# A change to a kernel

A Trainium2 kernel in Tile. Each change is traced through the code before it is run; then its result is given, and at the end why.

## The inputs

From the reference program:

~~~python
D_MODEL = 2048
BATCH = 1
SEQ = 256
DEPTH = 1
D_MLSTM = D_MODEL // 2
N_MLSTM_HEADS = 4
DV_HEAD = D_MLSTM // N_MLSTM_HEADS
DQK_HEAD = DV_HEAD // 2
D_QK = N_MLSTM_HEADS * DQK_HEAD
MLSTM_CHUNK = 128
CONV_WIDTH = 4
D_GMLP = D_MODEL - D_MLSTM
N_GMLP_GROUPS = 8
GMLP_GROUP = D_GMLP // N_GMLP_GROUPS
SPATIAL_CHUNK = 128
D_FF = 5632
N_SUBLAYERS = 3
N_MOD = 3
EPS = 1e-6
D_IN = 2 * D_QK + 2 * D_MLSTM + 2 * N_MLSTM_HEADS + 2 * D_GMLP
SPLITS = tuple(np.cumsum([D_QK, D_QK, D_MLSTM, D_MLSTM, N_MLSTM_HEADS, N_MLSTM_HEADS, D_GMLP])[:].tolist())
kernel_name = "hymba_style_mlstm_gmlp_macaron_adaln"
_first_inputs = setup_inputs
_narrow_inputs = setup_inputs
~~~

The reference program's inputs, by name, type and shape:

~~~text
x: float32 [1, 256, 2048]
c: float32 [1, 2048]
w_ada: float32 [1, 2048, 18432]
b_ada: float32 [1, 18432]
g_pre: float32 [1, 3, 2048]
g_post: float32 [1, 3, 2048]
w_ff_gate: float32 [1, 2, 2048, 5632]
w_ff_up: float32 [1, 2, 2048, 5632]
w_ff_down: float32 [1, 2, 5632, 2048]
w_in: float32 [1, 2048, 5128]
conv_w: float32 [1, 4, 1024]
conv_b: float32 [1, 1024]
b_igate: float32 [1, 4]
b_fgate: float32 [1, 4]
g_mhnorm: float32 [1, 4, 256]
gmlp_ln_g: float32 [1, 1024]
gmlp_ln_b: float32 [1, 1024]
w_spatial: float32 [1, 8, 128, 128]
b_spatial: float32 [1, 8, 128]
w_out: float32 [1, 2048, 2048]
~~~

## The kernel

This version passes the check below.

~~~python
from contextlib import ExitStack
import concourse.bass as bass
import concourse.tile as tile
from concourse import mybir
from concourse.masks import make_identity
from concourse._compat import with_exitstack
F32 = mybir.dt.float32
F32R = mybir.dt.float32r
AF = mybir.ActivationFunctionType
ALU = mybir.AluOpType
AX = mybir.AxisListType
P = 128
D = 2048
S = 256
NT = S // P
NK = D // P
FF = 5632
FB = 512
NBLK = FF // FB
EPS = 1e-6
H = 4
DV = 256
DM = 1024
BIG = 1.0e30
Q0, K0, V0, O0, G0, U0, GV0 = 0, 512, 1024, 2048, 3072, 3080, 4104
@with_exitstack
def tile_layer(
    ctx: ExitStack,
    tc: tile.TileContext,
    x, c, w_ada, b_ada, g_pre, g_post, w_ff_gate, w_ff_up, w_ff_down, w_in,
    conv_w, conv_b, b_igate, b_fgate, g_mhnorm, gmlp_ln_g, gmlp_ln_b,
    w_spatial, b_spatial, w_out, out,
):
    nc = tc.nc
    x, out, c = x[0], out[0], c[0]
    w_ada, b_ada, g_pre, g_post = w_ada[0], b_ada[0], g_pre[0], g_post[0]
    w_ff_gate, w_ff_up, w_ff_down = w_ff_gate[0], w_ff_up[0], w_ff_down[0]
    w_in, w_out, conv_w, conv_b = w_in[0], w_out[0], conv_w[0], conv_b[0]
    b_igate, b_fgate, g_mhnorm = b_igate[0], b_fgate[0], g_mhnorm[0]
    gmlp_ln_g, gmlp_ln_b = gmlp_ln_g[0], gmlp_ln_b[0]
    w_spatial, b_spatial = w_spatial[0], b_spatial[0]
    hpool = ctx.enter_context(tc.tile_pool(name="hpool", bufs=1))
    NW = 4
    wsp = ctx.enter_context(tc.tile_pool(name="wsp", bufs=NW))
    big = ctx.enter_context(tc.tile_pool(name="big", bufs=1))
    rawp = ctx.enter_context(tc.tile_pool(name="rawp", bufs=8))
    tp = ctx.enter_context(tc.tile_pool(name="tp", bufs=6))
    adap = ctx.enter_context(tc.tile_pool(name="adap", bufs=2))
    bigv = ctx.enter_context(tc.tile_pool(name="bigv", bufs=1))
    cpool = ctx.enter_context(tc.tile_pool(name="cpool", bufs=1))
    sm = ctx.enter_context(tc.tile_pool(name="sm", bufs=2))
    psp = ctx.enter_context(tc.tile_pool(name="psp", bufs=8, space=bass.MemoryType.PSUM))
    uid = [0]
    def nm(s):
        uid[0] += 1
        return f"{s}_{uid[0]}"
    def ps():
        return psp.tile([P, 512], F32, tag="ps", name=nm("ps"))
    def t2(shape=(P, 512), dtype=F32):
        return tp.tile(list(shape), dtype, tag="t2", name=nm("t2"))
    def small(shape, tag):
        return sm.tile(list(shape), F32, tag=tag, name=nm(tag))
    free_slots = list(range(9))
    VSLOT = 4
    class Half:
        def __init__(self, t):
            self.t = xt[:, t, :]
        def free(self):
            pass
    class Slot:
        def __init__(self, shape, dtype=F32):
            self.i = free_slots.pop(0)
            pool = bigv if self.i == VSLOT else big
            self.t = pool.tile(list(shape), dtype, tag=f"s{self.i}", name=nm("big"))
        def free(self):
            free_slots.append(self.i)
    ident = cpool.tile([P, P], F32, name="ident")
    make_identity(nc, ident)
    ones = cpool.tile([P, P], F32, name="ones")
    nc.gpsimd.memset(ones, 1.0)
    onesr = cpool.tile([P, P], F32R, name="onesr")
    nc.scalar.copy(onesr, ones)
    nhalf = cpool.tile([P, 8], F32, name="nhalf")
    nc.gpsimd.memset(nhalf, -0.5)
    xt = cpool.tile([P, NT, D], F32, name="xt")
    v2r, v1r = t2((64, P)), t2((P, P))
    nc.sync.dma_start(xt[:, 0, :], x[0:P, :])
    nc.sync.dma_start(v2r[0:16], c.rearrange("(k p) -> k p", p=P))
    nc.sync.dma_start(xt[:, 1, :], x[P:2 * P, :])
    nc.sync.dma_start(v2r[16:64], g_pre.rearrange("j (k p) -> (j k) p", p=P))
    nc.sync.dma_start(v1r, b_ada[0:P * P].rearrange("(k p) -> k p", p=P))
    v1 = cpool.tile([P, P], F32, name="v1")
    v2 = cpool.tile([P, 64], F32, name="v2")
    v3 = cpool.tile([P, 48], F32, name="v3")
    cs = cpool.tile([P, NK], F32, name="cs")
    pt = ps()
    nc.tensor.transpose(pt[:, 0:64], v2r, ident[0:64, 0:64])
    nc.scalar.activation(cs, pt[:, 0:16], AF.Silu)
    nc.vector.tensor_copy(v2, pt[:, 0:64])
    pt = ps()
    nc.tensor.transpose(pt[:, 0:P], v1r, ident)
    nc.vector.tensor_copy(v1, pt[:, 0:P])
    hh = hpool.tile([P, NK, S], F32R, name="hh")
    hl = hpool.tile([P, NK, S], F32R, name="hl")
    am = cpool.tile([P, 3, NK], F32, name="am")
    bm = cpool.tile([P, 3, NK], F32, name="bm")
    gg = [None]
    last_split = [None]
    floor = [None, None]
    last_update = [None]
    def behind(ins, other):
        if other is not None:
            tc.add_manual_dep(ins.ins, other.ins.name, mybir.DependencyInfo(
                mybir.DependencyClass.NoSync, mybir.DependencyReason.DATA), reason="order")
    def ada_sums(runs, n):
        acc = adap.tile([P, 2, 512], F32, tag="acc", name=nm("acc"))
        nk = 512 // n
        for k0 in range(0, NK, nk):
            raw = rawp.tile([P, nk, 2, n], F32, tag="raw", name=nm("raw"))
            if runs[1] == runs[0] + n:
                nc.sync.dma_start(
                    raw.rearrange("p k r n -> p k (r n)"),
                    w_ada[k0 * P:(k0 + nk) * P, runs[0]:runs[0] + 2 * n].rearrange("(k p) n -> p k n", p=P))
            else:
                for r in range(2):
                    nc.sync.dma_start(
                        raw[:, :, r, :], w_ada[k0 * P:(k0 + nk) * P, runs[r]:runs[r] + n].rearrange(
                            "(k p) n -> p k n", p=P))
            yield acc
            for j in range(nk):
                k = k0 + j
                a = acc[:, :, 0:n]
                if k == 0:
                    ins = nc.vector.tensor_scalar(a, raw[:, j, :, :], cs[:, 0:1], None, op0=ALU.mult)
                else:
                    ins = nc.vector.scalar_tensor_tensor(
                        a, raw[:, j, :, :], cs[:, k:k + 1], a, op0=ALU.mult, op1=ALU.add)
                if j == 0:
                    behind(ins, last_split[0])
    def ada_cols(a, r, c0, n):
        sub, kind = r // 3, r % 3
        m0, m = c0 // P, n // P
        pa = ps()
        for i in range(m):
            nc.tensor.transpose(pa[:, i * P:(i + 1) * P], a[:, i * P:(i + 1) * P], ident)
        bias = v1[:, r * NK + m0:r * NK + m0 + m]
        dst = (bm if kind == 0 else am)[:, sub, m0:m0 + m]
        nc.vector.tensor_reduce(out=dst, in_=pa[:, 0:n].rearrange("p (m k) -> p m k", k=P), axis=AX.X, op=ALU.add)
        if kind == 0:
            nc.vector.tensor_tensor(out=dst, in0=dst, in1=bias, op=ALU.add)
        else:
            nc.vector.scalar_tensor_tensor(dst, dst, 1.0, bias, op0=ALU.add, op1=ALU.add)
            gp = v2[:, 16 + sub * NK + m0:16 + sub * NK + m0 + m]
            nc.vector.tensor_tensor(out=dst, in0=dst, in1=gp, op=ALU.mult)
    def ada_row(a, sub, c0):
        if gg[0] is None:
            gg[0] = Slot((P, D))
        br = t2((1, 512))
        nc.sync.dma_start(br, b_ada[(3 * sub + 2) * D + c0:(3 * sub + 2) * D + c0 + 512].unsqueeze(0))
        gpb = t2()
        nc.sync.dma_start(gpb, g_post[sub, c0:c0 + 512].partition_broadcast(P))
        nc.vector.tensor_tensor(out=a[0:1, :], in0=a[0:1, :], in1=br, op=ALU.add)
        ah, al = t2(dtype=F32R), t2(dtype=F32R)
        split_act(ah, al, a)
        yield
        pa = ps()
        nc.tensor.matmul(pa, onesr, ah, start=True, stop=False)
        nc.tensor.matmul(pa, onesr, al, start=False, stop=True)
        nc.vector.scalar_tensor_tensor(
            gg[0].t[:, c0:c0 + 512], pa, 0.5 if sub != 1 else 1.0, gpb, op0=ALU.mult, op1=ALU.mult)
        yield
    def ada_unit(r, half):
        c0 = half * 1024
        for acc in ada_sums((r * D + c0, r * D + c0 + 512), 512):
            yield
        for i in range(2):
            if r % 3 == 2:
                pending.append(ada_row(acc[:, i, :], r // 3, c0 + i * 512))
            else:
                later(ada_cols, acc[:, i, :], r, c0 + i * 512, 512)
    class Side:
        def __init__(self, units, n_main):
            self.gens = [ada_unit(r, half) for r, half in units]
            self.rate = 8.0 * len(units) / max(1, n_main)
            self.credit = 0.0
        def step(self):
            self.credit += self.rate
            while self.credit >= 1.0 and self.gens:
                self.credit -= 1.0
                self._one()
        def _one(self):
            while self.gens:
                try:
                    next(self.gens[0])
                    return
                except StopIteration:
                    self.gens.pop(0)
        def drain(self):
            while self.gens:
                self._one()
            flush()
    side = [None]
    pending = []
    def later(fn, *args):
        def one():
            fn(*args)
            yield
        pending.append(one())
    def pump():
        while pending:
            g = pending.pop(0)
            try:
                next(g)
            except StopIteration:
                continue
            pending.insert(0, g)
            return
    def flush():
        while pending:
            pump()
    FULL = [(0, 4, 0), (4, 4, 4), (8, 4, 8), (12, 4, 12)]
    def load_w(src, k0, c0, w):
        raw = rawp.tile([P, 2, 512], F32, tag="raw", name=nm("raw"))
        nc.sync.dma_start(
            raw[:, :, 0:w], src[k0 * P:(k0 + 2) * P, c0:c0 + w].rearrange("(k p) n -> p k n", p=P))
        return raw
    def split_w(rawv, slot, w):
        if slot is None:
            wh = wsp.tile([P, 2, 512], F32R, tag="wh", name=nm("wh"))
            wl = wsp.tile([P, 2, 512], F32R, tag="wl", name=nm("wl"))
        else:
            wh, wl = slot[:, 0], slot[:, 1]
        wh, wl = wh[:, :, 0:w], wl[:, :, 0:w]
        behind(nc.scalar.copy(wh, rawv), floor[1])
        last_split[0] = nc.vector.tensor_tensor(out=wl, in0=rawv, in1=wh.bitcast(F32), op=ALU.subtract)
        behind(last_split[0], floor[0])
        return wh, wl
    def w_tiles(src, segs, c0, slots=(), w=512):
        i = 0
        for k0, nk, at in segs:
            for half in range(nk // 2):
                raw = load_w(src, at + 2 * half, c0, w)
                wh, wl = split_w(raw[:, :, 0:w], slots[i] if i < len(slots) else None, w)
                i += 1
                for j in range(2):
                    yield k0 + half * 2 + j, wh[:, j, :], wl[:, j, :]
                pump()
                if side[0] is not None:
                    side[0].step()
    def mm3(o, lh, ll, rh, rl, start, stop):
        nc.tensor.matmul(o, lh, rh, start=start, stop=False, skip_group_check=True)
        nc.tensor.matmul(o, lh, rl, start=False, stop=False, skip_group_check=True)
        nc.tensor.matmul(o, ll, rh, start=False, stop=stop, skip_group_check=True)
    def hold(src, segs, c0, nw):
        n = sum(nk for _, nk, _ in segs) // 2
        slots = [Slot((P, 2, 2, 512), F32R) for _ in range(n - nw)]
        return list(w_tiles(src, segs, c0, [None] * min(n, nw) + [s_.t for s_ in slots])), slots
    def proj_t(src, c0):
        banks = [ps(), ps()]
        for k, wh, wl in w_tiles(src, FULL, c0):
            for m in range(4):
                o = banks[m // 2][:, (m % 2) * S:(m % 2 + 1) * S]
                mm3(o, wh[:, m * P:(m + 1) * P], wl[:, m * P:(m + 1) * P],
                    hh[:, k, :], hl[:, k, :], k == 0 and m % 2 == 0, k == NK - 1)
        return banks
    def tok_mm(k, wh, wl, t, bank, first=0, last=NK - 1):
        mm3(bank, hh[:, k, t * P:(t + 1) * P], hl[:, k, t * P:(t + 1) * P], wh, wl, k == first, k == last)
    def proj_tok(src, c0, begun=None, w=512, segs=FULL, banks=None, first=0):
        if begun is not None:
            banks, segs = begun[0], FULL[begun[1]:]
        banks = banks or [ps(), ps()]
        last = segs[-1][0] + segs[-1][1] - 1
        for k, wh, wl in w_tiles(src, segs, c0, w=w):
            for t in range(NT):
                tok_mm(k, wh, wl, t, banks[t][:, 0:w], first, last)
        return banks
    def split_act(dh, dl, src):
        act = nc.scalar.copy(dh, src)
        return nc.vector.tensor_tensor(out=dl, in0=src, in1=dh.bitcast(F32), op=ALU.subtract), act
    def parts():
        p = small((P, 8), "parts")
        nc.gpsimd.memset(p[:, 3:4], EPS)
        return p
    def sumsq(p, q, src):
        junk = t2()
        nc.scalar.activation(junk, src, AF.Square, scale=float(D) ** -0.5, accum_out=p[:, q + q // 3:q + q // 3 + 1])
    def rstd_of(p):
        nc.vector.tensor_reduce(out=p[:, 5:6], in_=p[:, 0:4], axis=AX.X, op=ALU.add)
        nc.vector.tensor_tensor(out=p[:, 6:7], in0=p[:, 4:5], in1=p[:, 5:6], op=ALU.add)
        r = small((P, 1), "rstd")
        nc.gpsimd.tensor_tensor(out=r, in0=p[:, 6:7], in1=nhalf[:, 0:1], op=ALU.pow)
        return r
    def modulate(sub, k0, nk, src, n0, n1, act):
        w = n1 - n0
        hp = t2()[:, 0:nk * w].rearrange("p (k s) -> p k s", s=w)
        for j in range(nk):
            a, b = am[:, sub, k0 + j:k0 + j + 1], bm[:, sub, k0 + j:k0 + j + 1]
            sv = src[:, j * w:(j + 1) * w]
            if act:
                nc.scalar.activation(hp[:, j, :], sv, AF.Identity, bias=b, scale=a)
            else:
                nc.vector.tensor_scalar(hp[:, j, :], sv, a, b, op0=ALU.mult, op1=ALU.add)
        return split_act(hh[:, k0:k0 + nk, n0:n1], hl[:, k0:k0 + nk, n0:n1], hp)
    def x_sumsq(t):
        xp = parts()
        for q in range(4):
            sumsq(xp, q, xt[:, t, q * 512:(q + 1) * 512])
        return rstd_of(xp)
    def normed(t, q, r, after=None):
        n = t2()
        behind(nc.vector.tensor_scalar(n, xt[:, t, q * 512:(q + 1) * 512], r, None, op0=ALU.mult), after)
        return n
    def to_h(sub, t, q, n):
        for i in range(0, 4, 2):
            pn = ps()
            for j in range(2):
                nc.tensor.transpose(pn[:, j * P:(j + 1) * P], n[:, (i + j) * P:(i + j + 1) * P], ident)
            ins = modulate(sub, q * 4 + i, 2, pn, t * P, (t + 1) * P, i == 2)
        return ins
    def pre_norm_q(sub, q, rs, act=False):
        modulate_q(sub, q, transposed_q(q, rs), act)
    def transposed_q(q, rs):
        ns = [normed(t, q, rs[t]) for t in range(NT)]
        pns = [ps(), ps()]
        for k in range(4):
            for t in range(NT):
                transposed_to(pns, k, t, ns[t])
        return pns
    def transposed_to(pns, k, t, n):
        nc.tensor.transpose(pns[k // 2][:, (k % 2) * S + t * P:(k % 2) * S + (t + 1) * P], n[:, k * P:(k + 1) * P], ident)
    def modulate_q(sub, q, pns, act):
        for k2 in range(2):
            modulate(sub, q * 4 + k2 * 2, 2, pns[k2], 0, S, act or k2 == 1)
    def post_norm_t(y, t, r, z, last, xin):
        z3 = z(t)
        xp = None if last else parts()
        for q in range(4):
            c0 = q * 512
            last_update[0] = nc.vector.scalar_tensor_tensor(
                xt[:, t, c0:c0 + 512], z3 if q == 3 else y[t].t[:, c0:c0 + 512], r, xin[t].t[:, c0:c0 + 512],
                op0=ALU.mult, op1=ALU.add)
            if last:
                nc.sync.dma_start(out[t * P:(t + 1) * P, c0:c0 + 512], xt[:, t, c0:c0 + 512])
            else:
                sumsq(xp, q, xt[:, t, c0:c0 + 512])
        return None if last else rstd_of(xp)
    def times_gg(y, t, q, src=None):
        ys = y[t].t[:, q * 512:(q + 1) * 512]
        z = t2() if q == 3 else ys
        nc.vector.tensor_tensor(out=z, in0=ys if src is None else src, in1=gg[0].t[:, q * 512:(q + 1) * 512], op=ALU.mult)
        return z
    def early_w(src, c0, w):
        if src is None:
            return None
        tiles = []
        for half, h in enumerate((hh, hl)):
            raw = load_w(src, 2 * half, c0, w)
            v = h[:, 8:16, :].rearrange("p (a j u) s -> p a j (u s)", a=2, j=2)
            wh, wl = split_w(raw[:, :, 0:w], v, w)
            tiles += [(2 * half + j, wh[:, j, :], wl[:, j, :]) for j in range(2)]
        return tiles
    def boundary(last_mm, evac, times_g, xin, y, yp, free, early, ahead, nxt, src=None, c0=None, w=512):
        kept = [] if nxt is None else early + list(w_tiles(src, [(4, 2 * ahead, 4)], c0, w=w))
        last_mm(0)
        evac(0)
        r = rstd_of(yp[0])
        r0 = post_norm_t(y, 0, r, times_g, nxt is None, xin)
        if nxt is None:
            last_mm(1)
            evac(1)
            r = rstd_of(yp[1])
            post_norm_t(y, 1, r, times_g, True, xin)
            return None
        if ahead == 1:
            floor[0] = last_update[0]
            kept += list(w_tiles(src, [(6, 2, 6)], c0, w=w))
        n0 = [normed(0, q, r0) for q in range(2)]
        last_mm(1)
        for s_ in free:
            s_.free()
        banks = [ps(), ps()]
        evac(1)
        r = rstd_of(yp[1])
        to_h(nxt, 0, 0, n0[0])
        to_h(nxt, 0, 1, n0[1])
        for k, wh, wl in kept:
            tok_mm(k, wh, wl, 0, banks[0][:, 0:w])
        r1 = post_norm_t(y, 1, r, times_g, False, xin)
        pq = [[ps(), ps()] for _ in range(2)]
        for q in range(2):
            n = normed(0, 2 + q, r0, last_update[0])
            for k in range(4):
                transposed_to(pq[q], k, 0, n)
        n1 = [normed(1, q, r1) for q in range(2)]
        to_h(nxt, 1, 0, n1[0])
        floor[:] = to_h(nxt, 1, 1, n1[1])
        for k, wh, wl in kept[:4]:
            tok_mm(k, wh, wl, 1, banks[1][:, 0:w])
        n = normed(1, 2, r1)
        for k in range(4):
            transposed_to(pq[0], k, 1, n)
        modulate_q(nxt, 2, pq[0], False)
        for k, wh, wl in kept[4:]:
            tok_mm(k, wh, wl, 1, banks[1][:, 0:w])
        n = normed(1, 3, r1)
        for k in range(4):
            transposed_to(pq[1], k, 1, n)
        modulate_q(nxt, 3, pq[1], False)
        for s_ in y + xin + gg:
            s_.free()
        gg[0] = None
        return banks, 2
    def to_g(g, gts):
        for i in range(2):
            pg = ps()
            for j in range(2):
                for t in range(NT):
                    m = 2 * i + j
                    nc.tensor.transpose(pg[:, j * S + t * P:j * S + (t + 1) * P], gts[t][:, m * P:(m + 1) * P], ident)
            split_act(g.t[:, 0, 2 * i:2 * i + 2, :], g.t[:, 1, 2 * i:2 * i + 2, :],
                      pg.rearrange("p (k s) -> p k s", s=S))
            yield
    def swiglu_evac(g, gb, ub):
        gts = []
        for t in range(NT):
            sg, gt = t2(), t2()
            nc.scalar.activation(sg, gb[t], AF.Silu)
            nc.vector.tensor_tensor(out=gt, in0=sg, in1=ub[t], op=ALU.mult)
            gts.append(gt)
        yield
        yield
        yield from to_g(g, gts)
    def swiglu_sum(gb, ub, part):
        pv = part.t.rearrange("p k s -> p (k s)")
        gts = []
        for t in range(NT):
            sg, gt = t2(), t2()
            nc.vector.tensor_tensor(out=sg, in0=pv[:, t * 512:(t + 1) * 512], in1=gb[t], op=ALU.add)
            nc.scalar.activation(sg, sg, AF.Silu)
            nc.vector.tensor_tensor(out=gt, in0=pv[:, 1024 + t * 512:1024 + (t + 1) * 512], in1=ub[t], op=ALU.add)
            nc.vector.tensor_tensor(out=gt, in0=sg, in1=gt, op=ALU.mult)
            gts.append(gt)
        part.free()
        g = Slot((P, 2, 4, S), F32R)
        def rest():
            yield
            yield
            yield from to_g(g, gts)
        pending.append(rest())
        return g
    def ffn(idx, supers, begun, xin, nxt, nxt_src=None, nxt_c0=None, nxt_w=512):
        y = None
        yp = [parts() for _ in range(NT)]
        def evac_y(si, q, t, bank):
            ys = y[t].t[:, q * 512:(q + 1) * 512]
            if si == 0:
                nc.scalar.copy(ys, bank)
            else:
                nc.vector.tensor_tensor(out=ys, in0=ys, in1=bank, op=ALU.add)
            if si == len(supers) - 1:
                sumsq(yp[t], q, ys)
        for si, blocks in enumerate(supers):
            gs = []
            n = len(blocks)
            for b, segs, part, banks in blocks:
                if si == 0 and begun is not None and not gs:
                    gb = proj_tok(w_ff_gate[idx], b * FB, begun)
                    ub = proj_tok(w_ff_up[idx], b * FB)
                elif part is not None:
                    gb = proj_tok(w_ff_gate[idx], b * FB, segs=segs, first=segs[0][0])
                    ub = proj_tok(w_ff_up[idx], b * FB, segs=segs, first=segs[0][0])
                    flush()
                    gs.append(swiglu_sum(gb, ub, part))
                    continue
                else:
                    gb = proj_tok(w_ff_gate[idx], b * FB, segs=segs, banks=banks and banks[0])
                    ub = proj_tok(w_ff_up[idx], b * FB, segs=segs, banks=banks and banks[1])
                flush()
                gs.append(Slot((P, 2, 4, S), F32R))
                pending.append(swiglu_evac(gs[-1], gb, ub))
            if y is None:
                y = [Slot((P, D)) for _ in range(NT)] if xin[0].__class__ is Half else [Half(t) for t in range(NT)]
            rows = [(4 * i, 4, 4 * b[0]) for i, b in enumerate(blocks)]
            def mms(k, wh, wl, t):
                g = gs[k // 4].t
                mm3(banks[t], g[:, 0, k % 4, t * P:(t + 1) * P], g[:, 1, k % 4, t * P:(t + 1) * P],
                    wh, wl, k == 0, k == 4 * n - 1)
            for q in range(4):
                banks = [ps(), ps()]
                if si == len(supers) - 1 and q == 2:
                    for s_ in xin:
                        s_.t
                if si == len(supers) - 1 and q == 3:
                    flush()
                    if side[0] is not None:
                        side[0].drain()
                    early = early_w(nxt_src, nxt_c0, nxt_w)
                    kept, slots = hold(w_ff_down[idx], rows, q * 512, NW if nxt is None else 3)
                    def last_mm(t):
                        for k, wh, wl in kept:
                            mms(k, wh, wl, t)
                    return boundary(last_mm, lambda t: evac_y(si, q, t, banks[t]), lambda t: times_gg(y, t, q), xin, y, yp, slots + gs,
                                    early, 1, nxt, nxt_src, nxt_c0, nxt_w)
                else:
                    for k, wh, wl in w_tiles(w_ff_down[idx], rows, q * 512):
                        for t in range(NT):
                            mms(k, wh, wl, t)
                    for t in range(NT):
                        later(evac_y, si, q, t, banks[t])
                        if si == len(supers) - 1:
                            later(times_gg, y, t, q)
            if si < len(supers) - 1:
                for g in gs:
                    g.free()
    gate_up = (w_ff_gate[0], w_ff_up[0])
    rs = [x_sumsq(t) for t in range(NT)]
    def ada_pair(c0, n):
        for acc in ada_sums((D + c0, c0), n):
            yield
        for i in range(2):
            ada_cols(acc[:, i, 0:n], 1 - i, c0, n)
    ns = [normed(t, 0, rs[t]) for t in range(NT)]
    pns = [ps() for _ in range(4)]
    for k in range(4):
        for t in range(NT):
            nc.tensor.transpose(pns[k][:, t * P:(t + 1) * P], ns[t][:, k * P:(k + 1) * P], ident)
    for _ in ada_pair(0, 512):
        pass
    for k in range(4):
        ins = modulate(0, k, 1, pns[k], 0, S, k % 2 == 1)
        if k == 0:
            floor[0] = ins[0]
    def spill(part, u, banks):
        for i in range(2):
            nc.scalar.copy(part.t.rearrange("p k s -> p (k s)")[:, u * 1024 + i * 512:u * 1024 + (i + 1) * 512],
                           banks[i])
            yield
    class First:
        def __init__(self):
            self.credit = 0.0
            self.rate = 0.9
            self.q = 1
            self.gen = ada_pair(512, 512)
        def step(self):
            if self.gen is None:
                ffn0_side.step()
                return
            self.credit += self.rate
            while self.credit >= 1.0 and self.gen:
                self.credit -= 1.0
                self.one()
        def one(self):
            try:
                next(self.gen)
            except StopIteration:
                pre_norm_q(0, self.q, rs, True)
                self.q += 1
                self.gen = ada_pair(self.q * 512, 512) if self.q < 4 else None
                self.one() if self.gen else None
        def until(self, q):
            while self.q <= q:
                self.one()
    first = First()
    side[0] = first
    ffn0_side = Side([(r, i) for r in (3, 4, 2, 6) for i in range(2)], 97)
    supers = [[], [], []]
    for bs, n in (((0, 1, 2, 3, 4), 1), ((5, 6), 2), ((7,), 3)):
        first.until(n - 1)
        for b in bs:
            part = Slot((P, 8, S))
            supers[0 if n > 1 else 1 if b < 4 else 2].append((b, FULL[n:], part, None))
            for u in range(2):
                pending.append(spill(part, u, proj_tok(gate_up[u], b * FB, segs=FULL[:n])))
        first.rate = 1.0 if n == 1 else 0.67
    first.until(2)
    banks = [proj_tok(gate_up[u], 8 * FB, segs=FULL[:3]) for u in range(2)]
    supers[0].insert(0, (8, FULL[3:], None, banks))
    first.until(3)
    flush()
    supers[2] += [(b, FULL, None, None) for b in (9, 10)]
    side[0] = ffn0_side
    class Reload:
        def __init__(self, t):
            self.slot = None
            self.t_ = t
        @property
        def t(self):
            if self.slot is None:
                self.slot = Slot((P, D))
                nc.sync.dma_start(self.slot.t, x[self.t_ * P:(self.t_ + 1) * P, :])
            return self.slot.t
        def free(self):
            self.slot.free()
    xin = [Reload(t) for t in range(NT)]
    blocks = [(4718, 410), (4308, 410), (3896, 412), (3484, 412), (G0, 412)]
    begun = ffn(0, supers, None, xin, 1, w_in, *blocks[0])
    side[0] = None
    mix_side = Side([(5, 0), (5, 1), (7, 0), (7, 1)], 1)
    mix_side.rate = 0.35
    v3r = t2((48, P))
    nc.sync.dma_start(v3r[0:32], conv_w.rearrange("j (k p) -> (j k) p", p=P))
    nc.sync.dma_start(v3r[32:40], conv_b.rearrange("(k p) -> k p", p=P))
    nc.sync.dma_start(v3r[40:48], b_spatial)
    pt = ps()
    nc.tensor.transpose(pt[:, 0:48], v3r, ident[0:48, 0:48])
    nc.vector.tensor_copy(v3, pt[:, 0:48])
    lng = Slot((P, 2, DM))
    nc.sync.dma_start(lng.t[:, 0, :], gmlp_ln_g.partition_broadcast(P))
    nc.sync.dma_start(lng.t[:, 1, :], gmlp_ln_b.partition_broadcast(P))
    wst_s = Slot((P, 8, P))
    wst = wst_s.t
    wspr = Slot((P, 8, P))
    nc.sync.dma_start(wspr.t, w_spatial.rearrange("g t s -> t g s"))
    for i in range(2):
        pw = ps()
        for j in range(4):
            nc.tensor.transpose(pw[:, j * P:(j + 1) * P], wspr.t[:, i * 4 + j, :], ident)
        nc.scalar.copy(wst[:, i * 4:i * 4 + 4, :], pw.rearrange("p (g t) -> p g t", t=P))
    nc.gpsimd.affine_select(out=wst, in_=wst, pattern=[[0, 8], [1, P]], compare_op=ALU.is_ge,
                            fill=0.0, base=0, channel_multiplier=-1)
    wspr.free()
    gbias = cpool.tile([P, 8], F32, name="gbias")
    nc.sync.dma_start(gbias[:, 0:4], b_igate.partition_broadcast(P))
    nc.sync.dma_start(gbias[:, 4:8], b_fgate.partition_broadcast(P))
    gv = Slot((P, NT, DM))
    gu = Slot((P, NT, DM))
    gx = cpool.tile([P, NT, 8], F32, name="gx")
    def part_of(c0, w, lo, n):
        a, b = max(c0, lo), min(c0 + w, lo + n)
        return (a - c0, b - c0, a - lo, b - lo) if a < b else None
    def gated_norm(t):
        st = small((P, 2, 6), "bst")
        for i in range(2):
            nc.vector.bn_stats(out=st[:, i, :], in_=gv.t[:, t, i * 512:(i + 1) * 512])
        mv = small((P, 2), "bmv")
        nc.vector.bn_aggr(out=mv, in_=st)
        ve = small((P, 1), "bve")
        nc.vector.tensor_scalar(ve, mv[:, 1:2], EPS, None, op0=ALU.add)
        r = small((P, 1), "brs")
        nc.gpsimd.tensor_tensor(out=r, in0=ve, in1=nhalf[:, 0:1], op=ALU.pow)
        yield
        for i in range(2):
            gvs = gv.t[:, t, i * 512:(i + 1) * 512]
            nc.vector.tensor_scalar(gvs, gvs, mv[:, 0:1], r, op0=ALU.subtract, op1=ALU.mult)
            nc.vector.tensor_tensor(out=gvs, in0=gvs, in1=lng.t[:, 0, i * 512:(i + 1) * 512], op=ALU.mult)
            nc.vector.tensor_tensor(out=gvs, in0=gvs, in1=lng.t[:, 1, i * 512:(i + 1) * 512], op=ALU.add)
            yield
    for i, (c0, w) in enumerate(blocks):
        banks = proj_tok(w_in, c0, begun if i == 0 else None, w)
        side[0] = mix_side
        for t in range(NT):
            for lo, dst in ((GV0, gv), (U0, gu)):
                pt_ = part_of(c0, w, lo, DM)
                if pt_:
                    nc.scalar.activation(dst.t[:, t, pt_[2]:pt_[3]], banks[t][:, pt_[0]:pt_[1]], AF.Gelu_apprx_tanh)
            pt_ = part_of(c0, w, G0, 8)
            if pt_:
                nc.vector.tensor_tensor(out=gx[:, t, :], in0=banks[t][:, 0:8], in1=gbias, op=ALU.add)
        if i == 2:
            for t in range(NT):
                pending.append(gated_norm(t))
    flush()
    lng.free()
    ea = cpool.tile([P, NT, 4], F32, name="ea")
    lf = cpool.tile([P, NT, 4], F32, name="lf")
    ai = cpool.tile([P, NT, 4], F32, name="ai")
    a0b = cpool.tile([P, 4], F32, name="a0b")
    mprev = cpool.tile([P, 4], F32, name="mprev")
    em = cpool.tile([P, 8], F32, name="em")
    pp_s = Slot((P, 13, P))
    pp = pp_s.t[:, 0:12, :].rearrange("p (h a) l -> p h a l", a=3)
    umask = pp_s.t[:, 12, :]
    nc.gpsimd.affine_select(out=umask, in_=ones, pattern=[[1, P]], compare_op=ALU.is_ge,
                            fill=0.0, base=0, channel_multiplier=-1)
    def gates():
        nc.vector.scalar_tensor_tensor(ea, gx[:, :, 4:8], -1.0, gx[:, :, 4:8], op0=ALU.mult, op1=ALU.max)
        nc.scalar.activation(ea, ea, AF.Exp, scale=-1.0)
        nc.scalar.activation(ea, ea, AF.Ln, bias=1.0)
        nc.vector.tensor_scalar(lf, gx[:, :, 4:8], 0.0, None, op0=ALU.min)
        nc.vector.tensor_tensor(out=lf, in0=lf, in1=ea, op=ALU.subtract)
        yield
        dus = []
        for t in range(NT):
            du = t2()
            nc.vector.tensor_tensor(
                out=du.rearrange("p (h l) -> p h l", l=P), in0=umask.unsqueeze(1).to_broadcast([P, 4, P]),
                in1=lf[:, t, :].unsqueeze(2).to_broadcast([P, 4, P]), op=ALU.mult)
            dus.append(du)
        yield
        pb = ps()
        nc.tensor.matmul(pb[:, 0:8], umask, lf.rearrange("p t h -> p (t h)"), start=True, stop=True)
        nc.vector.tensor_tensor(out=ai, in0=gx[:, :, 0:4], in1=pb[:, 0:8].rearrange("p (t h) -> p t h", h=4),
                                op=ALU.subtract)
        dis = []
        for t in range(NT):
            di = t2()
            nc.vector.tensor_tensor(
                out=di.rearrange("p (h l) -> p h l", l=P), in0=ident.unsqueeze(1).to_broadcast([P, 4, P]),
                in1=ai[:, t, :].unsqueeze(2).to_broadcast([P, 4, P]), op=ALU.mult)
            dis.append(di)
        yield
        for t in range(NT):
            pbr, par = ps(), ps()
            nc.tensor.matmul(pbr, ones, dus[t], start=True, stop=True)
            nc.tensor.matmul(par, ones, dis[t], start=True, stop=True)
            ar, br, mr = t2(), t2(), t2()
            nc.scalar.copy(ar, par)
            nc.scalar.copy(br, pbr)
            yield
            for h in range(H):
                sl = slice(h * P, (h + 1) * P)
                nc.vector.tensor_tensor_scan(mr[:, sl], ar[:, sl], ar[:, sl],
                                             0.0 if t == 0 else mprev[:, h:h + 1], op0=ALU.max, op1=ALU.max)
            br3 = br.rearrange("p (h l) -> p h l", l=P)
            mr3 = mr.rearrange("p (h l) -> p h l", l=P)
            mm_ = t2()
            nc.gpsimd.affine_select(out=mm_.rearrange("p (h l) -> p h l", l=P), in_=mr3,
                                    pattern=[[0, 4], [1, P]], compare_op=ALU.is_ge, fill=BIG,
                                    base=0, channel_multiplier=-1)
            if t == 0:
                nc.vector.tensor_tensor(out=mprev, in0=br3[:, :, P - 1], in1=mr3[:, :, P - 1], op=ALU.add)
                nc.vector.tensor_tensor(out=a0b, in0=ai[:, 0, :], in1=br3[:, :, P - 1], op=ALU.add)
            mt = t2()
            nc.vector.tensor_tensor(out=mt, in0=mr, in1=br, op=ALU.add)
            for h in range(H):
                sl = slice(h * P, (h + 1) * P)
                nc.scalar.activation(pp[:, h, 2 * t, :], mm_[:, sl], AF.Exp, bias=ai[:, t, h:h + 1], scale=-1.0)
                if t == 1:
                    nc.scalar.activation(pp[:, h, 1, :], mr[:, sl], AF.Exp, bias=a0b[:, h:h + 1], scale=-1.0)
            yield
            pe = ps()
            for h in range(H):
                nc.tensor.transpose(pe[:, h * P:(h + 1) * P], mt[:, h * P:(h + 1) * P], ident)
            nc.scalar.activation(em[:, t * 4:t * 4 + 4], pe.rearrange("p (h l) -> p h l", l=P)[:, :, 0], AF.Exp,
                                 scale=-1.0)
            yield
    cat = [None] * 4
    def to_cat(src, base, k2):
        pc = ps()
        for j in range(2):
            k = k2 * 2 + j
            for t in range(NT):
                nc.tensor.transpose(pc[:, j * S + t * P:j * S + (t + 1) * P], src.t[:, t, k * P:(k + 1) * P], ident)
        split_act(cat[base].t[:, k2 * 2:k2 * 2 + 2, :], cat[base + 1].t[:, k2 * 2:k2 * 2 + 2, :],
                  pc.rearrange("p (k s) -> p k s", s=S))
    def spatial():
        for i in range(2):
            for t in range(NT):
                pz = ps()
                for j in range(4):
                    g = i * 4 + j
                    nc.tensor.matmul(pz[:, j * P:(j + 1) * P], wst[:, g, :], gv.t[:, t, g * P:(g + 1) * P],
                                     start=True, stop=True)
                for j in range(4):
                    g = i * 4 + j
                    us = gu.t[:, t, g * P:(g + 1) * P]
                    nc.vector.scalar_tensor_tensor(us, pz[:, j * P:(j + 1) * P], v3[:, 40 + g:41 + g], us,
                                                   op0=ALU.add, op1=ALU.mult)
                yield
        gv.free()
        wst_s.free()
        cat[2], cat[3] = Slot((P, 8, S), F32R), Slot((P, 8, S), F32R)
        for k2 in range(4):
            to_cat(gu, 2, k2)
            yield
        gu.free()
    qk = Slot((P, 8, S))
    def conv(i, banks):
        for m in range(4):
            ch = i * 4 + m
            srcp = banks[m // 2][:, (m % 2) * S:(m % 2 + 1) * S]
            dst = qk.t[:, ch, :]
            nc.vector.tensor_scalar(dst, srcp, v3[:, 24 + ch:25 + ch], v3[:, 32 + ch:33 + ch],
                                    op0=ALU.mult, op1=ALU.add)
            for j in (2, 1, 0):
                sh = 3 - j
                nc.vector.scalar_tensor_tensor(
                    dst[:, sh:S], srcp[:, 0:S - sh], v3[:, j * 8 + ch:j * 8 + ch + 1], dst[:, sh:S],
                    op0=ALU.mult, op1=ALU.add)
            nc.scalar.activation(dst, dst, AF.Silu)
            if m % 2:
                yield
    pending.append(gates())
    pending.append(spatial())
    for i in range(2):
        banks = proj_t(w_in, i * 512)
        pending.insert(0, conv(i, banks))
    vv = Slot((P, NT, H, DV + 1))
    nc.gpsimd.memset(vv.t[:, :, :, DV:DV + 1], 1.0)
    mix_side.rate = 0.6
    def v_half(i):
        banks = proj_tok(w_in, V0 + i * 512)
        for t in range(NT):
            nc.scalar.copy(vv.t[:, t, 2 * i:2 * i + 2, 0:DV], banks[t].rearrange("p (h e) -> p h e", e=DV))
    v_half(0)
    flush()
    sps = []
    def scores():
        for h in range(H):
            pS = ps()
            nc.tensor.matmul(pS[:, 0:S], qk.t[:, 4 + h, 0:P], qk.t[:, h, :], start=True, stop=True)
            nc.tensor.matmul(pS[:, S:S + P], qk.t[:, 4 + h, P:S], qk.t[:, h, P:S], start=True, stop=True)
            sp = t2((P, 384))
            nc.vector.scalar_tensor_tensor(
                sp, pS[:, 0:384], float(P) ** -0.5, pp[:, h, :, :].rearrange("p a l -> p (a l)"),
                op0=ALU.mult, op1=ALU.mult)
            sps.append(sp)
            yield
    pending.append(scores())
    v_half(1)
    flush()
    qk.free()
    pp_s.free()
    mix_side.rate = 0.9
    so = Slot((P, NT, DM))
    gmb = Slot((P, DM))
    nc.sync.dma_start(gmb.t, g_mhnorm.rearrange("h e -> (h e)").partition_broadcast(P))
    num = Slot((P, NT, H, DV))
    den = cpool.tile([P, NT, H], F32, name="den")
    nsq = cpool.tile([P, NT, 4], F32, name="nsq")
    rec = cpool.tile([P, 8], F32, name="rec")
    qv = cpool.tile([P, 8], F32, name="qv")
    fac = cpool.tile([P, 8], F32, name="fac")
    def values():
        for h in range(H):
            sp = sps[h]
            pn = [ps()[:, 0:DV + 1] for _ in range(NT)]
            nc.tensor.matmul(pn[0], sp[:, 0:P], vv.t[:, 0, h, :], start=True, stop=True)
            nc.tensor.matmul(pn[1], sp[:, P:2 * P], vv.t[:, 0, h, :], start=True, stop=False)
            nc.tensor.matmul(pn[1], sp[:, 2 * P:3 * P], vv.t[:, 1, h, :], start=False, stop=True)
            for t in range(NT):
                nc.scalar.copy(num.t[:, t, h, :], pn[t][:, 0:DV])
                nc.vector.tensor_copy(den[:, t, h:h + 1], pn[t][:, DV:DV + 1])
                junk = t2((P, DV))
                nc.scalar.activation(junk, num.t[:, t, h, :], AF.Square, accum_out=nsq[:, t, h:h + 1])
            yield
        dn = den.rearrange("p t h -> p (t h)")
        nc.vector.scalar_tensor_tensor(rec, dn, -1.0, dn, op0=ALU.mult, op1=ALU.max)
        nc.vector.tensor_tensor(out=rec, in0=rec, in1=em, op=ALU.max)
        nc.vector.reciprocal(out=rec, in_=rec)
        nc.vector.tensor_tensor(out=qv, in0=nsq.rearrange("p t h -> p (t h)"), in1=rec, op=ALU.mult)
        nc.vector.tensor_tensor(out=qv, in0=qv, in1=rec, op=ALU.mult)
        nc.vector.tensor_scalar(qv, qv, 1.0 / DV, EPS, op0=ALU.mult, op1=ALU.add)
        nc.gpsimd.tensor_tensor(out=qv, in0=qv, in1=nhalf, op=ALU.pow)
        nc.vector.tensor_tensor(out=fac, in0=qv, in1=rec, op=ALU.mult)
        yield
    pending.append(values())
    for i in range(2):
        banks = proj_tok(w_in, O0 + i * 512)
        for t in range(NT):
            ss = so.t[:, t, i * 512:(i + 1) * 512]
            nc.scalar.activation(ss, banks[t], AF.Sigmoid)
            nc.vector.tensor_tensor(out=ss, in0=ss, in1=gmb.t[:, i * 512:(i + 1) * 512], op=ALU.mult)
    flush()
    vv.free()
    gmb.free()
    cat[0], cat[1] = Slot((P, 8, S), F32R), Slot((P, 8, S), F32R)
    def heads():
        for h in range(H):
            hs = slice(h * DV, (h + 1) * DV)
            for t in range(NT):
                nc.vector.scalar_tensor_tensor(so.t[:, t, hs], num.t[:, t, h, :], fac[:, t * 4 + h:t * 4 + h + 1],
                                               so.t[:, t, hs], op0=ALU.mult, op1=ALU.mult)
            if h:
                to_cat(so, 0, h - 1)
                yield
        to_cat(so, 0, H - 1)
        yield
    yp = [parts() for _ in range(NT)]
    y = None
    def wo_mm(k, wh, wl, t, bank):
        ch, cl = cat[2 * (k // 8)].t, cat[2 * (k // 8) + 1].t
        mm3(bank, ch[:, k % 8, t * P:(t + 1) * P], cl[:, k % 8, t * P:(t + 1) * P], wh, wl, k == 8, k == 7)
    def wo_half(q, half, banks):
        for k, wh, wl in w_tiles(w_out, FULL[2:] if half == 0 else FULL[:2], q * 512):
            for t in range(NT):
                wo_mm(k, wh, wl, t, banks[t])
    def wo_evac(q, t, bank):
        sumsq(yp[t], q, bank)
    mix_side.rate = 1.0
    pending.append(heads())
    b0 = [ps(), ps()]
    wo_half(0, 0, b0)
    flush()
    num.free()
    so.free()
    y = [Slot((P, D)) for _ in range(NT)]
    for q in range(4):
        banks = b0 if q == 0 else [ps(), ps()]
        if q:
            wo_half(q, 0, banks)
        if q < 3:
            wo_half(q, 1, banks)
            for t in range(NT):
                later(wo_evac, q, t, banks[t])
                later(times_gg, y, t, q, banks[t])
        else:
            flush()
            side[0].drain()
            early = early_w(w_ff_gate[1], 0, 512)
            kept, slots = hold(w_out, FULL[:2], q * 512, 2)
            def last_mm(t):
                for k, wh, wl in kept:
                    wo_mm(k, wh, wl, t, banks[t])
            side[0] = None
            begun = boundary(last_mm, lambda t: wo_evac(q, t, banks[t]),
                             lambda t: times_gg(y, t, q, banks[t]), [Half(t) for t in range(NT)], y, yp, slots + cat,
                             early, 2, 2, w_ff_gate[1], 0)
    side[0] = Side([(8, i) for i in range(2)], 100)
    whole = [(b, FULL, None, None) for b in range(NBLK)]
    ffn(1, [whole[0:4], whole[4:8], whole[8:11]], begun, [Half(t) for t in range(NT)], None)
_INS = ["x", "c", "w_ada", "b_ada", "g_pre", "g_post", "w_ff_gate", "w_ff_up", "w_ff_down", "w_in",
        "conv_w", "conv_b", "b_igate", "b_fgate", "g_mhnorm", "gmlp_ln_g", "gmlp_ln_b",
        "w_spatial", "b_spatial", "w_out"]
_OUTS = [((1, 256, 2048), "float32")]
def kernel(**inputs):
    import numpy as _np
    import concourse.bacc as _bacc
    import concourse.tile as _tile
    from concourse import mybir as _mybir
    from concourse.bass_utils import run_bass_kernel_spmd as _run
    nc = _bacc.Bacc("TRN2", target_bir_lowering=False, num_devices=1)
    arrays, args = {}, []
    for name in _INS:
        a = _np.ascontiguousarray(inputs[name])
        arrays[f"in_{name}_dram"] = a
        args.append(nc.dram_tensor(f"in_{name}_dram", a.shape, _mybir.dt.from_np(a.dtype), kind="ExternalInput").ap())
    for i, (shape, dtype) in enumerate(_OUTS):
        dt = _mybir.dt.from_np(_np.dtype(dtype))
        args.append(nc.dram_tensor(f"out_{i}_dram", shape, dt, kind="ExternalOutput").ap())
    with _tile.TileContext(nc) as tc:
        tile_layer(tc, *args)
    r = _run(nc, [arrays], core_ids=[0])
    return r.results[0]["out_0_dram"]
~~~

## The check

Each version is built for the chip and then run in the instruction-level simulator with its race detector on. The run must end, and the outputs must be finite and agree with the reference within bounds. A version can fail by a data race, a semaphore race, a deadlock, NaN or inf, wrong values, a read of memory that it has not written, or a refusal by the build. The simulator fills memory that was never written with NaN and refuses most reads of bytes that still belong to an earlier tile. Tile gives a tile its slot at its first write; tiles of one tag take their slots in the order in which the code first writes them, while other ready work may be reordered; a deadlock over slots is found when the kernel is built.

## Change 1, to the kernel above

~~~diff
--- before.py
+++ after.py
@@ -410,6 +410,18 @@
             s_.free()
         gg[0] = None
         return banks, 2
+    def to_g_blocks(g, gts):
+        gf = adap.tile([P, 4, S], F32, tag="acc", name=nm("gf"))
+        for t in range(NT):
+            g3 = gts[t].rearrange("p (m c) -> p m c", c=P)
+            for b in range(4):
+                for q in range(4):
+                    nc.vector.transpose(gf[q * 32:(q + 1) * 32, :, t * P + b * 32:t * P + (b + 1) * 32],
+                                        g3[b * 32:(b + 1) * 32, :, q * 32:(q + 1) * 32])
+            yield
+        for i in range(2):
+            split_act(g.t[:, 0, 2 * i:2 * i + 2, :], g.t[:, 1, 2 * i:2 * i + 2, :], gf[:, 2 * i:2 * i + 2, :])
+        yield
     def to_g(g, gts):
         for i in range(2):
             pg = ps()
@@ -420,7 +432,7 @@
             split_act(g.t[:, 0, 2 * i:2 * i + 2, :], g.t[:, 1, 2 * i:2 * i + 2, :],
                       pg.rearrange("p (k s) -> p k s", s=S))
             yield
-    def swiglu_evac(g, gb, ub):
+    def swiglu_evac(g, gb, ub, blocks):
         gts = []
         for t in range(NT):
             sg, gt = t2(), t2()
@@ -428,8 +440,11 @@
             nc.vector.tensor_tensor(out=gt, in0=sg, in1=ub[t], op=ALU.mult)
             gts.append(gt)
         yield
-        yield
-        yield from to_g(g, gts)
+        if blocks:
+            yield from to_g_blocks(g, gts)
+        else:
+            yield
+            yield from to_g(g, gts)
     def swiglu_sum(gb, ub, part):
         pv = part.t.rearrange("p k s -> p (k s)")
         gts = []
@@ -477,7 +492,7 @@
                     ub = proj_tok(w_ff_up[idx], b * FB, segs=segs, banks=banks and banks[1])
                 flush()
                 gs.append(Slot((P, 2, 4, S), F32R))
-                pending.append(swiglu_evac(gs[-1], gb, ub))
+                pending.append(swiglu_evac(gs[-1], gb, ub, idx == 1))
             if y is None:
                 y = [Slot((P, D)) for _ in range(NT)] if xin[0].__class__ is Half else [Half(t) for t in range(NT)]
             rows = [(4 * i, 4, 4 * b[0]) for i, b in enumerate(blocks)]
~~~

### Trace

**Step 1. The hunks, in order.**
- Hunk 1 adds `to_g_blocks`. It takes a tile `gf` of `[P, 4, S]` F32 from `adap` under tag `"acc"`, makes 32 VectorE transposes from `gts` (tag `"t2"`) into it, then two `split_act` calls into `g.t`.
- Hunk 2 gives `swiglu_evac` a fourth parameter `blocks`.
- Hunk 3 branches after the first `yield`: the new path drops the bare second `yield` and goes through `gf`; the old path keeps it. The new path uses no PSUM bank.
- Hunk 4 passes `idx == 1` from `ffn`.

**Step 2. Who takes the new path?** `swiglu_evac` has one call site, and it passes four arguments. `ffn(0, ...)` gives False, `ffn(1, ...)` gives True. `swiglu_sum` calls `to_g` itself, and only for a non-None `part`; `whole` in the second call has `None` there. So all 11 blocks of the second feed-forward, and no others, take `to_g_blocks`.

**Step 3. Are the index maps right?** `g3` is `gts[t]` as `[P, 4, 128]`, with element (p, m, c) at column m·128+c. A transpose reads `g3[b*32:(b+1)*32, :, q*32:(q+1)*32]`, which is 32 partitions × 4 × 32, and writes `gf[q*32:(q+1)*32, :, t*P+b*32 : ...]`, also 32 × 4 × 32. The Trainium skill's VectorE page says this transpose works on independent 32×32 blocks. Each m is one run of 32, so block m gives gf[q·32+i, m, t·128+b·32+j] = g3[b·32+j, m, q·32+i].

First trip, t=0, b=0, q=0: channels 0-31, tokens 0-31. Middle, t=0, b=2, q=1: tokens 64-95 of partitions 64-95 go to channels 32-63, columns 64-95. Last, t=1, b=3, q=3: columns 224-255 in partitions 96-127. The old path put `gts[t][:, m*P:(m+1)*P]` transposed at column t·128 of chunk m. The two layouts agree.

**Step 4. Is every byte of `gf` written before it is read?** Per t, 4 b × 4 q × 4 m blocks cover 128 partitions × 4 × 128 columns. Both t are written before the loop with `split_act`, which reads `gf[:, 0:2, :]` and `gf[:, 2:4, :]`. Nothing remains unwritten.

**Step 5. Are the operands legal?** Source and destination are F32 in SBUF, starting at partitions 0, 32, 64 or 96, with dim 0 stepping one row and m and column as steps inside a partition. The source and destination quadrants differ when b ≠ q. The skill's hang rule for VectorE concerns two SBUF inputs in different quadrants; a transpose has one input, so it is never an A. The held model permits an output quadrant that changes. The skill lists the engine's transpose as SBUF to SBUF with both dimensions multiples of 32, and 32 × 128 fits. Whether the builder takes a 3-D view here is not in the printed lines; the flattened order is the same on both sides. `split_act` then reads two SBUF tensors in one subtract, both from partition 0, with shape `[P, 2, 256]` throughout, and `dh` is written as F32R by ScalarE, as the matmul's operand was before.

**Step 6. Space.** `acc` is 2·512·4 = 4096 bytes per partition; `gf` is 4·256·4 = 4096. The tag's size does not grow, so only the two slots are shared differently.

**Step 7. Can the two `"acc"` slots deadlock?** The second feed-forward sets `Side([(8, i) for i in range(2)], 100)`, rate 16/100 = 0.16. Call A the accumulator of the first unit and B that of the second. The n-th `next` falls near step 6.25·n. `ada_sums` with n=512 yields 16 times, writing one trip later, so A is first written at next 2, step 13.

Block 0 has 4 gate steps and 8 up steps, so its evacuation starts at step 13 and `gf` is first written at step 14: A plus one `gf`, two slots. Each later block passes `flush()` before the next `swiglu_evac` is appended, so one `gf` ends in code before another starts.

Next 17, about step 107, finishes A and appends two `ada_row`; B's `acc` is only named there. Super 0 is 60 + 32 = 92 steps, so block 4 gates on 93-100 and ups on 101-108. The pump at 108 begins `ada_row`, and the `flush()` after 108 completes both. A's last reader is thus in code before block 4's `gf`, first written at about 110. B is first written at next 18, about step 113. Never are three alive.

**Step 8. The end of B.** Next 33 falls near step 207. Super 2 starts at 189; block 8 gates 189-196, ups 197-204, then its evacuation pumps at 205 to 208. `gf` and B hold the two slots; the `ada_row` pair queues behind and reads B. Does `ada_row` need anything `gf` blocks? Its slots come from `t2` and, for `pa`, from `ps`, and `gf` already holds its own slot, so its 32 transposes run and free the `gts`. The next `gf` comes only after a `flush()`. No cycle forms. The `behind` edges tie the accumulator's writes to an earlier `last_split`, so no edge points backwards.

**Step 9. Is `g` written before the down matmuls in code order?** The new generator needs four pumps: SiLU, t=0, t=1, splits. The old one also finished at its fourth. `w_tiles` pumps after its two yields. In a super of 4 blocks the last block's k=12 comes after six pumps. In super 2, n=3, k=8 comes after exactly four, provided the evacuation is first in `pending`; it is, because `flush()` precedes its append and the `ada_row` pair was flushed long before step 237. The splits are therefore issued at pump four, just before the first read. This is exact, with no spare pump, yet in order.

**Step 10. The `t2` ring and the neighbours.** The `gts` of t=0 are last read at pump two and of t=1 at pump three, where the old path kept both until pump four, so pressure on six slots falls. The PSUM ring loses two `pg` per block. On VectorE the new transposes follow `tensor_tensor` writes of `gt`; that read-after-write needs a wait, and Tile emits it from access history. ScalarE's `split_act` copy of `gf` is a tracked cross-engine read. The reuse of an `acc` slot by `gf` is guarded by the tile release.

**Step 11. Weighing.** No certain fault was met. The riskiest new access is `nc.vector.transpose(gf[q * 32:(q + 1) * 32, :, ...` in a slot of tag `"acc"`; the `flush()` before each append closes the slot question, and the whole coverage by b, q and t closes the values. What remains is the builder's acceptance of the 3-D transposed view. The forecast is that the version passes.

Verdict before the run: it passes the check (chance of passing: 77 in 100).

### Result

The version passed the check. It also gave the right result on a Trainium2 chip.

## Why change 1 passed

A near version read memory that it had not written, or went out of bounds:

~~~text
RuntimeError: Attempt to read data for sbuf tensor big_2179_11098 (id: 1940) accessed memory that's potentially conflicting with
  - big_1749_8844 (line 74, id: 1554)
~~~

From that version to this one:

~~~diff
--- before.py
+++ after.py
@@ -419,9 +419,8 @@
                     nc.vector.transpose(gf[q * 32:(q + 1) * 32, :, t * P + b * 32:t * P + (b + 1) * 32],
                                         g3[b * 32:(b + 1) * 32, :, q * 32:(q + 1) * 32])
-                if b % 2:
-                    yield
+            yield
         for i in range(2):
             split_act(g.t[:, 0, 2 * i:2 * i + 2, :], g.t[:, 1, 2 * i:2 * i + 2, :], gf[:, 2 * i:2 * i + 2, :])
-            yield
+        yield
     def to_g(g, gts):
         for i in range(2):
@@ -442,6 +441,9 @@
             gts.append(gt)
         yield
-        yield
-        yield from (to_g_blocks if blocks else to_g)(g, gts)
+        if blocks:
+            yield from to_g_blocks(g, gts)
+        else:
+            yield
+            yield from to_g(g, gts)
     def swiglu_sum(gb, ub, part):
         pv = part.t.rearrange("p k s -> p (k s)")
~~~

The pass hangs on when `split_act` fills `g.t` relative to the down matmuls that read it through `mms`. `w_tiles` hands out two k and then calls `pump()` once, so the last block's first read comes after six pumps in a super of 4 blocks (k=12) and after four in the super of 3 (k=8).

Here pump one does SiLU, pumps two and three the transposes of t=0 and t=1, and pump four both `split_act` calls. The lines that keep this are the single `yield` per t and the `if blocks:` branch that drops the bare second `yield`. In the super of 3, writing is complete with no pump to spare.

The near version kept that second `yield`, yielded twice per t and once per split. Its splits fell at pumps seven and eight, after k=12 (six pumps) and k=8 (four) had been read. In program order the matmul read a `g` not yet written, so there was no earlier write to wait for. The message fits: a `Slot` tile, `big_2179_11098`, was read where `big_1749_8844` still counted. Likely the first victim is the last block of the first super of `ffn(1, ...)`; the message names no reader.

The deciding rule comes from the code: a tile's writer must be traced before its reader.

The trace in hindsight. The forecast was right. Step 9 decided it: four pumps needed, "exactly four" given at k=8, six at k=12; the recount agrees. Steps 7 and 8 also recount: the ends of the accumulators near steps 107 and 207, B first written near 113, never three `"acc"` tiles alive. Steps 3 and 5 rested on a guess about unprinted builder behaviour, that the 3-D view in `nc.vector.transpose` is taken as separate 32×32 blocks per m; the simulator pass settles acceptance and values there, and the right result on the chip settles them for the hardware.

To carry over. When a change alters the yields of a generator that fills a tile in step with a weight loop, count its pumps to the last write against the pumps before the first read, in the shortest loop.
